# A change to a kernel

A Trainium2 kernel in raw Bass. Each change is traced through the code before it is run; then its result is given, and at the end why.

## The inputs

From the reference program:

~~~python
D_MODEL = 1024
BATCH = 1
SEQ = 256
DEPTH = 2
HEAD_DIM = 64
ROT_DIM = HEAD_DIM // 4
ROPE_THETA = 500000.0
EPS = 1e-6
Q_BLOCK = 128
A_HEADS = 4
IDX_HEADS = 8
IDX_DIM = 64
INDEX_TOPK = 256
B_HEADS = 4
MOBA_BLOCK = 256
MOBA_TOPK = 3
MOBA_Q_CHUNK = 16
C_HEADS = 4
C_VDIM = 2 * HEAD_DIM
D_FF = 2816
WIDTH_A = A_HEADS * HEAD_DIM
WIDTH_B = B_HEADS * HEAD_DIM
WIDTH_C = C_HEADS * C_VDIM
MIX_WIDTH = WIDTH_A + WIDTH_B + WIDTH_C
IN_SPLITS = (A_HEADS * HEAD_DIM, HEAD_DIM, HEAD_DIM, IDX_HEADS * IDX_DIM, IDX_DIM, IDX_HEADS,
             B_HEADS * HEAD_DIM, B_HEADS * HEAD_DIM, B_HEADS * HEAD_DIM,
             C_HEADS * 2 * HEAD_DIM, C_HEADS * 2 * HEAD_DIM, C_HEADS * C_VDIM,
             D_MODEL, D_MODEL, D_MODEL)
IN_WIDTH = sum(IN_SPLITS)
SSD_EXPAND = 2
SSD_D_INNER = SSD_EXPAND * D_MODEL
SSD_HEAD_DIM = 64
SSD_HEADS = SSD_D_INNER // SSD_HEAD_DIM
SSD_GROUPS = 4
SSD_HPG = SSD_HEADS // SSD_GROUPS
SSD_STATE = 128
SSD_CONV = 4
SSD_CHUNK = 128
def setup_inputs(seed=0):
    out = dict(first_inputs(seed))
    for name, value in second_inputs(seed + 1).items():
        if name != "x":
            out[name + "_2"] = value
    return out
def setup_inputs(seed=0):
    import zlib
    import numpy as np
    out = dict(_drawn_inputs(seed))
    spreads = {}
    factors = {'diff_subln_g': 3.215,
     'ln_ffn1_2': 5.673,
     'ln_mix_2': 3.231,
     'conv_b_2': 4.037,
     'ssd_norm_2': 19.364,
     'q_lora_norm_2': 8.0,
     'kv_lora_norm_2': 8.0,
     'q_norm_2': 8.0,
     'k_norm_2': 8.0,
     'ln_ffn2_2': 6.806,
     'd_skip_2': 8.0}
    for name, (base, spread) in spreads.items():
        noise = np.random.default_rng([zlib.crc32(name.encode()), seed]).standard_normal(out[name].shape)
        drawn = base * np.exp(spread * noise) if base else spread * noise
        out[name] = __import__('jax').numpy.asarray(drawn.astype(out[name].dtype))
    for name, factor in factors.items():
        out[name] = (out[name] * factor).astype(out[name].dtype)
    return out
~~~

## The kernel

This version passes the check below. Parts that the changes do not touch are left out, as marked.

~~~python
import concourse.bass as bass
from concourse import mybir
import numpy as np
import contextlib
F32 = mybir.dt.float32
F32R = mybir.dt.float32r
I32 = mybir.dt.int32
ALU = mybir.AluOpType
ACT = mybir.ActivationFunctionType
AX = mybir.AxisListType
T, DM, DF = 256, 1024, 2816
NP = DF // 256
NS, NR = 3, 3
# ... lines 14 to 22 left out
NCONST = 840
FFN = [(_w, _i) for _i in range(NP) for _w in ("g", "u")] + [("d", _i) for _i in range(NP)]
UP_AT = {i: FFN.index(("u", i)) for i in range(NP)}
# ... lines 26 to 34 stand in the diff
        ("gate1", 1), ("z", 4), ("z", 5), ("z", 6), ("z", 7)]
PHASES = []
for _l in range(2):
    PHASES += [("ffn", _l, 0), ("mix1", _l, 0), ("ffn", _l, 1)]
for _l in range(2):
    PHASES += [("ffn", _l, 2), ("mix2", _l, 0), ("ffn", _l, 3)]
# ... lines 41 to 53 left out
    def then_inc(self, sem, n):
        return self
class Lane:
# ... lines 57 to 60 left out
    def done(self, *name):
        self.n += 1
        if name:
            assert self.eng is not None or name not in self.names, name
            self.names[name] = self.n
        return self.sem, 1
    def also(self, *name):
        self.names[name] = self.n
    def last(self):
        return self.sem, self.n
    def wait_ge(self, sem, n):
        if self.held.get(id(sem), 0) < n:
            self.held[id(sem)] = n
            if self.eng is not None:
                self.eng.wait_ge(sem, n)
    def matmul(self, o, l, r, start, stop):
        return self.eng.matmul(o, l, r, start=start, stop=stop) if self.eng else Said()
    def transpose(self, o, v, ident):
        return self.eng.transpose(o, v, ident) if self.eng else Said()
    def activation(self, o, v, f, **kw):
        return self.eng.activation(o, v, f, **kw) if self.eng else Said()
    def tensor_tensor(self, o, a, b, op):
        return self.eng.tensor_tensor(o, a, b, op) if self.eng else Said()
# ... lines 84 to 111 left out
        self.before, self.after = [[] for _ in range(n)], [[] for _ in range(n)]
        self.asked = []
    def add(self, step, where, what, key=None, nbanks=0, bufs=()):
        t = Task(what, key, nbanks, bufs)
        (self.before if where == 0 else self.after)[step].append(t)
# ... lines 117 to 130 left out
    S = Steps(33)
    add = S.add
# ... lines 133 to 158 left out
    for kind, x, s, nm, tn, av in HEADS1:
        k = 1 if kind == "c" else 2
        pt = tuple((m + i) % 3 for i in range(k))
        before = [key for key, _ in had][-2:-1]
        last = [key for key, own in had if set(own) & set(pt)][-1:]
# ... lines 164 to 181 left out
    S = Steps(54)
    add = S.add
# ... lines 184 to 199 left out
    at = {}
    for s, (kind, j) in enumerate(mix2_tiles()):
# ... lines 202 to 248 left out
    for kind, j in MIX2:
# ... lines 250 to 253 left out
    last, n, out = {b: -1 for b in range(4, 8)}, 0, {}
    order = [("cq", 0), ("dkv", 0)]
    for kind, j in MIX2:
# ... lines 257 to 268 left out
def build(nc, I, consts, out, phases=PHASES):
# ... lines 270 to 273 left out
    def sb(name, shape, dt, off=None):
        size = (int(np.prod(shape[1:])) * mybir.dt.size(dt) + 31) // 32 * 32
        if off is None:
            off = where[0]
            where[0] += size
        return nc.alloc_sbuf_tensor_at(name, shape, dt, offset=1152 + off)
    PE, SC, VE, GP, SP = (Lane(sem(n)) for n in ("pe_done", "act_done", "dve_done", "pool_done", "sp_done"))
    known = {}
    def at(*name):
        return known[name] if known else (PE.sem, 1)
    ST = sb("ST", [128, NS, 2048], F32)
    WH = sb("WH", [128, NR, 2048], F32R)
    WL = sb("WL", [128, NR, 2048], F32R)
# ... lines 287 to 291 left out
    RL = sb("RL", [128, 16, T], F32R)
    C = sb("C", [128, NCONST], F32)
    GC = sb("GC", [128, 4, 128], F32)
    RBC = sb("RBC", [128, T], F32)
    SM = sb("SM", [128, 320], F32)
    QKG = sb("QKG", [128, 2, 6, 64], F32)
    RC1, RS1 = sb("RC1", [128, 2, 16], F32), sb("RS1", [128, 2, 16], F32)
    RC2, RS2 = sb("RC2", [128, 2, 64], F32), sb("RS2", [128, 2, 64], F32)
    ARENA = where[0]
    PS = ctx.enter_context(nc.psum_tensor("PS", [128, 8, 512], F32))
    def ar(name, shape, off, dt=F32):
        return sb(name, shape, dt, ARENA + off)
# ... lines 304 to 315 left out
    POS, POF = ar("POS", [128, 4], 11264, I32), ar("POF", [128, 4], 11296)
    ANG = [ar("ANG0", [128, 3, 2, 8], 11328), ar("ANG1", [128, 3, 2, 32], 11520)]
    GS = [ar(f"GS{i}", [128, 2, T], a)[:, :, :] for i, a in enumerate((79872, 18432))]
# ... lines 319 to 326 stand in the diff
    TH += [XHL[:, 4 * i:4 * i + 4].rearrange("p k a t -> p (k a t)") for i in range(2)]
    UM = TS[2][:, 0:512]
    G3 = ar("G3", [128, 3, 2, DM], 0)
# ... lines 330 to 381 left out
    plan, T0 = [], []
# ... lines 383 to 426 left out
        for kind, j in MIX2:
# ... lines 428 to 446 left out
    for kind, l, j in phases:
        T0.append(len(plan))
        if kind == "ffn":
            plan_ffn(l, j)
        elif kind == "mix1":
            plan_mix1(l)
# ... lines 453 to 459 stand in the diff
    s_st = [sem(f"st{i}_landed") for i in range(NS)]
    s_cut = {i: [sem(f"tile{i}_part{j}_landed") for j in range(n)] for i, n in CUT.items()}
    s_gain, s_x = sem("gains_landed"), [sem("x0_landed"), sem("x1_landed")]
# ... lines 463 to 466 left out
    landed, rounds = {}, [0] * NS
    for i, (k, cols, pieces) in enumerate(plan):
        if i not in CUT:
            rounds[i % NS] += 16 * len(pieces)
            landed[i] = (s_st[i % NS], rounds[i % NS])
# ... lines 472 to 497 left out
        kind, l, j = phases[p]
# ... lines 499 to 510 left out
    TURNS = {"qi": (0, 0, 4, QTI), "ki": (1, 384, 1, KTI), "qa": (1, 0, 2, QTA), "ka": (1, 256, 1, KTA),
             "qb": (0, 0, 2, QTB), "kb": (0, 256, 2, KTB), "qc": (1, 0, 4, QTC), "kc": (0, 0, 4, KTC)}
    HEADS = {"misc": (1, 5, ((0, 4, 0), (4, 1, 1))), "qkb": (0, 8, ((0, 4, 2), (4, 4, 3))), "qc": (1, 8, ((0, 8, 4),)),
# ... lines 514 to 527 left out
        kind = phases[p - 1][0]
        return T0[p - 1] + (DOWN + NP - 1 if kind == "ffn" else OUT0[kind] + 1 + 2 * h)
    freed = {}
    def clear(*banks):
        for b in banks:
            if b in freed:
                PE.wait_ge(*at(*freed[b]))
    def turn_x(e, p, own, h):
        src = X if not own else MG if phases[p][0] == "mix1" else M1
        for k in range(4 * h, 4 * h + 4):
            b = XBANKS[own][k]
            clear(b)
            for t in range(2):
                if own:
# ... lines 542 to 545 left out
            m.then_inc(*e.done("xt", p, own, k))
            freed[b] = ("xl", p, own, k)
    def turn_gains(e, gi, b):
# ... lines 549 to 551 left out
        freed[b] = ("gc", gi)
    def r_row(e, p, b):
        clear(b)
        e.wait_ge(*at("rr", p))
        for t in range(2):
# ... lines 557 to 578 stand in the diff
            if tile not in CUT:
# ... lines 580 to 599 stand in the diff
            if p == 0 and s == 18:
                e.wait_ge(s_const, NCONSTS)
                for gi in range(1, 4):
# ... lines 603 to 605 left out
            for k in range(8):
# ... lines 607 to 612 left out
                for f in range(2):
                    e.matmul(PS[:, b + f, :], wh[:, k, of(f)], XHL[:, k, :, :].rearrange("p a t -> p (a t)"), k == 0, False)
                for f in range(2):
                    m = e.matmul(PS[:, b + f, 0:256], wl[:, k, of(f)], XH[:, k, :], False, k == 7)
            m.then_inc(*e.done("tile", tile))
            freed[b] = freed[b + 1] = ("us" if what == "u" else "gs", p, i)
            if s == 2:
                r_row(e, p, 3)
    def wide(e, tile, hi, lo, ks, banks, first, last, cols, off=0):
        wh, wl = view(WH, tile), view(WL, tile)
        for k in ks:
            for t in range(2):
                o, w = PS[:, banks[t], 0:cols], slice(off, off + cols)
                e.matmul(o, hi[:, k, of(t)], wh[:, k - ks[0], w], k == first, False)
# ... lines 627 to 629 left out
    def first_tile(e, p, banks, cols):
        for k in range(4):
# ... lines 632 to 634 left out
            wh, wl = view(WH, T0[p]), view(WL, T0[p])
# ... lines 636 to 641 left out
    def square_out(e, p, s):
# ... lines 643 to 645 left out
        wh, wl = view(WH, tile), view(WL, tile)
# ... lines 647 to 670 left out
    def tensor_task1(e, p, w):
        what, key, banks = w.what, w.key, w.banks
        first = p == 1
        clear(*banks)
        if what == "tr":
            name, c0 = key
            u, a, n, _ = TURNS[name]
# ... lines 678 to 690 left out
        elif what == "sc":
# ... lines 692 to 695 left out
            for hh in range(2):
                m = tensor_qk(e, banks[hh], hh, q[:, x], k[:, 0 if kind == "a" else x])
                m.then_inc(*e.done("sc", p, key, hh))
                freed[banks[hh]] = ("least", p, key, hh)
        elif what == "tn":
            e.wait_ge(*at("nm", p, key))
            for hh in range(len(banks)):
                for q in range(3):
                    m = e.transpose(PS[:, banks[hh], of(q)], SB[:, w.bufs[0][hh], of(q)], ident)
                m.then_inc(*e.done("tn", p, key, hh))
                freed[banks[hh]] = ("pt", p, key, hh)
        elif what == "av":
            kind, x = key
            b = banks[0]
            for hh, j in enumerate(w.bufs[1]):
                e.wait_ge(*at("pt", p, key, hh))
# ... lines 712 to 734 left out
    def tensor_mix1(e, p):
        for s in range(33):
# ... lines 737 to 758 left out
            elif s < 27:
# ... lines 760 to 762 left out
                for n in range(2):
                    banks = (4 * br + 2 * n, 4 * br + 2 * n + 1)
                    clear(*banks)
                    for t in range(2):
                        for k in range(2):
                            wh, wl, c = view(WH, tile), view(WL, tile), 2 * br + k
# ... lines 769 to 775 left out
            elif s < 29:
                n, banks = s - 27, (4, 5) if s == 27 else (6, 7)
                clear(*banks)
                wh, wl = view(WH, tile), view(WL, tile)
# ... lines 780 to 796 left out
    def tensor_task2(e, p, w):
# ... lines 798 to 909 left out
        elif what == "hy":
# ... lines 911 to 913 left out
            for pr in range(2):
                b, ch = banks[pr], 2 * key + pr
                for h in range(2):
                    hh = 2 * pr + h
# ... lines 918 to 930 left out
    def tensor_mix2(e, p):
        seen = {}
        for s in range(54):
# ... lines 934 to 941 left out
            if kind in ("xbc", "z"):
                b = banks[0]
                clear(b)
                wh, wl = view(WH, tile), view(WL, tile)
# ... lines 946 to 994 left out
            elif kind == "ssd":
# ... lines 996 to 1004 left out
                for t in range(2):
                    freed[banks[t]] = ("g", p, t, j)
# ... lines 1007 to 1010 left out
    def tensor_program(e):
        freed.clear()
# ... lines 1013 to 1016 left out
        for p, (kind, l, j) in enumerate(phases):
            if kind == "ffn":
# ... lines 1019 to 1021 left out
            else:
                tensor_mix2(e, p)
# ... lines 1024 to 1030 stand in the diff
        e.activation(WH[:, i % NR, a:n], ST[:, i % NS, a:n], ACT.Copy).then_inc(*e.done("hi", i))
    def weights_hi_part(e, i, j):
        m = plan[i][0] * plan[i][1] // CUT[i]
        e.wait_ge(s_cut[i][j], 16)
        e.activation(WH[:, i, j * m:(j + 1) * m], ST[:, i, j * m:(j + 1) * m], ACT.Copy).then_inc(*e.done("hi", i, j))
    def gains_at(p):
        kind, l, j = phases[p]
        return rows["norm_g" if kind == "mix1" or kind == "ffn" and j < 2 else
                    "ln_mix" if kind == "mix2" else ("ln_ffn1", "ln_ffn2")[j - 2]][0]
    def split_x_hi(e, p, own, h):
        if p or own:
            e.wait_ge(*at("tile", x_left(p, own, h)))
        if not own:
            e.wait_ge(*at("gc", gains_at(p)))
        for k in range(4 * h, 4 * h + 4):
            e.wait_ge(*at("xt", p, own, k))
            e.activation(XH[:, k, :], PS[:, XBANKS[own][k], 0:256], ACT.Copy,
                         scale=0.5 if own else gain(p, k)).then_inc(*e.done("xh", p, own, k))
# ... lines 1049 to 1056 left out
    def scalar_tables(e):
        e.wait_ge(*at("le"))
        e.activation(LE, LE, ACT.Exp).then_inc(*e.done("lexp"))
        for blk, (RC, RS, nf) in enumerate(((RC1, RS1, 8), (RC2, RS2, 32))):
            e.wait_ge(*at("angle", blk))
# ... lines 1062 to 1076 stand in the diff
            for i in range(NP):
                if s == UP_AT[i] + 1:
                    e.wait_ge(*at("tile", t0 + UP_AT[i]))
                    e.wait_ge(*at("gs", p, i))
                    e.activation(EB[:, :, :], PS[:, 6:8, 256:512], ACT.Copy).then_inc(*e.done("ub", p, i))
                if s == GATE_AT[i] + 1:
                    e.wait_ge(*at("tile", t0 + GATE_AT[i]))
                    if i:
                        e.wait_ge(*at("us", p, i - 1))
                    e.activation(EB[:, :, :], PS[:, 4:6, 256:512], ACT.Copy).then_inc(*e.done("gb", p, i))
            if s == 0 and p == 0:
                split_x_hi(e, p, "", 1)
                for j in range(CUT[1]):
# ... lines 1090 to 1103 stand in the diff
                    split_x_hi(e, p + 1, "", 0)
            else:
                weights_hi(e, t0 + s + 2)
# ... lines 1107 to 1114 stand in the diff
                if s == max(UP_AT[i] + 1, 3):
                    e.wait_ge(*at("gg", p, i))
# ... lines 1117 to 1124 stand in the diff
        if j == 0:
            split_x_hi(e, p, "o", 1)
        if j == 3 and p + 1 < len(phases):
            split_x_hi(e, p + 1, "", 0)
    def scalar_task1(e, p, w):
        what, key, banks = w.what, w.key, w.banks
        l = phases[p][1]
        if what == "ev":
# ... lines 1133 to 1144 left out
            e.activation(o[:, 0, 0:cols], PS[:, b, 0:cols], ACT.Copy, scale=RR[:, 0:1]).then_inc(*e.done("ev", p, name, 0))
# ... lines 1146 to 1152 left out
        elif what == "tr":
            name, c0 = key
            _, _, n, o = TURNS[name]
            m = min(2, n - c0)
            e.wait_ge(*at("tr", p, name, c0))
            e.activation(o[:, c0:c0 + m, :], PS[:, banks[0], 0:m * 256].rearrange("p (c t) -> p c t", c=m),
                         ACT.Copy).then_inc(*e.done("turned", p, name, c0))
        elif what == "hn":
            u, nh, _ = HEADS[key]
# ... lines 1162 to 1175 left out
        elif what == "ex":
            for hh in range(2):
                i = w.bufs[0][hh]
                e.wait_ge(*at("least", p, key, hh))
# ... lines 1180 to 1183 left out
        elif what == "nm" and key[0] != "c":
            e.wait_ge(*at("ri", p, key))
            for i in w.bufs[0]:
                for t, (_, c) in enumerate(TILES):
                    e.activation(SB[:, i, c], SB[:, i, c], ACT.Copy, scale=RI[:, 2 * i + t:2 * i + t + 1]).then_inc(*e.done())
            e.also("nm", p, key)
        elif what == "tn":
            if w.bufs[3]:
                e.wait_ge(*at("av", p, w.bufs[3]))
            for hh, b in enumerate(banks):
                e.wait_ge(*at("tn", p, key, hh))
                e.activation(PT[:, w.bufs[1][hh], :], PS[:, b, 0:384], ACT.Copy).then_inc(*e.done("pt", p, key, hh))
        elif what == "av":
            kind, x = key
            e.wait_ge(*at("av", p, key))
            if kind == "c":
                e.activation(OC[:, :, x * 128:(x + 1) * 128], PS[:, banks[0], 0:256].rearrange("p (t e) -> p t e", t=2),
                             ACT.Copy).then_inc(*e.done("oc", p, x))
            else:
                c = 2 * (kind == "b") + x
                e.activation(RH[:, c, :], PS[:, banks[0], 0:256], ACT.Copy).then_inc(*e.done("oh", p, c))
# ... lines 1205 to 1233 left out
    def scalar_task2(e, p, w):
# ... lines 1235 to 1237 left out
        if what == "ev":
# ... lines 1239 to 1242 left out
            e.activation(o[:, 0, 0:cols], PS[:, b, 0:cols], ACT.Copy, scale=RR[:, 0:1]).then_inc(*e.done("ev", p, key, 0))
# ... lines 1244 to 1288 left out
        elif what == "uq":
            b = MIX2B["uq", key][0]
            e.wait_ge(*at("tile", T0[p] + MIX2T.index(("uq", key))))
            e.wait_ge(*at("r12", p))
            e.activation(QB[:, 0, key, :], PS[:, b, 0:384], ACT.Copy, scale=R12[:, 0:1]).then_inc(*e.done("uq", p, key, 0))
# ... lines 1294 to 1320 left out
        elif what == "tq":
# ... lines 1322 to 1325 left out
            else:
                e.wait_ge(*at("tile", T0[p] + MIX2T.index(("uq", 3))))
            e.wait_ge(*at("tq", p, key, 0))
            e.activation(QNT[:, i2], two[0], ACT.Copy).then_inc(*e.done("qt", p, key, 0))
            e.wait_ge(*at("tq", p, key, 1))
            e.activation(KNT[i2][:, :, :], two[1], ACT.Copy, scale=GKQ[:, l:l + 1]).then_inc(*e.done("qt", p, key, 1))
            e.wait_ge(*at("tq", p, key, 2))
            e.activation(QRT[:, i2], PS[:, banks[2], :].rearrange("p (h t) -> p h t", h=2), ACT.Copy).then_inc(*e.done("qt", p, key, 2))
# ... lines 1334 to 1341 left out
        elif what == "tn":
            for h in range(2):
# ... lines 1344 to 1348 left out
                e.activation(PT2[:, h, :], PS[:, banks[h], 0:384], ACT.Copy).then_inc(*e.done("pt", p, key, h))
        elif what == "av":
            for h in range(2):
                e.wait_ge(*at("av", p, key, h))
                e.activation(RH[:, 8 + 2 * key + h, :], PS[:, banks[h], 0:256],
                             ACT.Copy).then_inc(*e.done("oh", p, 2 * key + h))
        elif what in ("gate2", "gate1"):
            b = MIX2B[what, key][0]
            e.wait_ge(*at("tile", T0[p] + MIX2T.index((what, key)) + 1))
# ... lines 1358 to 1364 left out
        elif what == "gb":
# ... lines 1366 to 1368 left out
            e.activation(BTK[:, :], PS[:, banks[0], 0:128], ACT.Copy).then_inc(*e.done("btk", p, key))
        elif what == "gs":
# ... lines 1371 to 1373 left out
            e.activation(STT[key % 2][:, :], PS[:, banks[0], :], ACT.Copy).then_inc(*e.done("st", p, key))
        elif what == "ha":
# ... lines 1376 to 1378 left out
            for hh in range(4):
                for c in range(2):
                    v = ME[i][:, hh, c, :]
                    e.activation(v, v, ACT.Relu, scale=-1.0, bias=PAC[:, c, 4 * key + hh:4 * key + hh + 1]).then_inc(*e.done())
# ... lines 1383 to 1395 left out
    def scalar_mix2(e, p):
        for s in range(54):
# ... lines 1398 to 1404 left out
            weights_hi(e, T0[p] + s + 2)
# ... lines 1406 to 1415 left out
    def scalar_program(e):
        e.wait_ge(*at("eps"))
        e.activation(EPSC, EPSC, ACT.Copy).then_inc(*e.done("eps1"))
# ... lines 1419 to 1422 left out
        for p, (kind, l, j) in enumerate(phases):
            if kind == "ffn":
                scalar_ffn(e, p)
            elif kind == "mix1":
                scalar_mix1(e, p)
            else:
                scalar_mix2(e, p)
# ... lines 1430 to 1436 stand in the diff
    def weights_lo_part(e, i, j):
        m = plan[i][0] * plan[i][1] // CUT[i]
        c = slice(j * m, (j + 1) * m)
        e.wait_ge(*at("hi", i, j))
        e.tensor_tensor(WL[:, i, c], ST[:, i, c], WH[:, i, c].bitcast(F32), ALU.subtract).then_inc(*e.done("lo", i, j))
        if j == CUT[i] - 1:
            e.also("lo", i)
    def split_x_lo(e, p, own, h):
        for k in range(4 * h, 4 * h + 4):
            e.wait_ge(*at("xh", p, own, k))
            e.stt(XL[:, k, :], PS[:, XBANKS[own][k], 0:256], 0.5 if own else gain(p, k), XH[:, k, :].bitcast(F32),
                  ALU.mult, ALU.subtract).then_inc(*e.done("xl", p, own, k))
# ... lines 1449 to 1461 left out
    def vector_tables(e):
# ... lines 1463 to 1468 left out
        for blk, inv in enumerate((const("inv1"), const("inv2"))):
# ... lines 1470 to 1475 left out
            e.tensor_scalar(N, N, MAGIC, None, ALU.subtract).then_inc(*e.done())
# ... lines 1477 to 1483 left out
    def vector_tables_end(e):
        e.wait_ge(*at("lexp"))
        for l in range(2):
            e.tensor_tensor(LNEG[:, l:l + 1], LE[:, 2 * l + 1:2 * l + 2], LE[:, 2 * l:2 * l + 1],
                            ALU.subtract).then_inc(*e.done())
        e.wait_ge(*e.last())
        for l in range(2):
            e.tensor_scalar(LNEG[:, l:l + 1], LNEG[:, l:l + 1], float(LAM0[l]), None, ALU.subtract).then_inc(*e.done("lam", l))
        for blk, (RC, RS, nf) in enumerate(((RC1, RS1, 8), (RC2, RS2, 32))):
            e.wait_ge(*at("cos", blk))
            e.tensor_scalar(RS[:, :, 0:nf], RS[:, :, nf:2 * nf], -1.0, None, ALU.mult).then_inc(*e.done())
            e.tensor_copy(RC[:, :, nf:2 * nf], RC[:, :, 0:nf]).then_inc(*e.done("rope_tables", blk))
    def residual(e, p, t, n, b):
        e.wait_ge(*at("o", p, t, n))
# ... lines 1498 to 1507 stand in the diff
        e.stt(x, PS[:, MBANK[name], :], f, x, ALU.mult, ALU.add).then_inc(*e.done(*done))
    def add_um(e, p, t, n):
        x = X[:, t, half(n)]
        e.tensor_tensor(x, x, UM, ALU.add).then_inc(*e.done("xu", p, t, n))
    def vector_ffn(e, p):
        t0 = T0[p]
        for s in range(len(FFN)):
# ... lines 1515 to 1521 stand in the diff
                    e.tensor_tensor(GS[i % 2], GS[i % 2], RBC[:, :].unsqueeze(1).to_broadcast([128, 2, T]),
                                    ALU.mult).then_inc(*e.done("gg", p, i))
                if s == GATE_AT[i] + 1:
                    e.wait_ge(*at("gb", p, i))
                    e.wait_ge(*e.last())
                    e.tensor_tensor(GS[i % 2], PS[:, 4:6, 0:256], EB[:, :, :], ALU.add).then_inc(*e.done("gs", p, i))
            if s == 0:
                split_x_lo(e, p, "", 1)
# ... lines 1530 to 1541 stand in the diff
                row_end(e, p, 3)
            for i in range(NP):
# ... lines 1544 to 1554 stand in the diff
                for gi in range(1, 4):
                    gains_end(e, gi, gi - 1)
                vector_tables_end(e)
# ... lines 1558 to 1583 stand in the diff
        l = phases[p][1]
        h4 = U[u][:, :, 0:nh * 64].rearrange("p t (h d) -> p t h d", d=64)
        e.wait_ge(*at("hr", p, key))
# ... lines 1587 to 1605 left out
    def vector_task1(e, p, w):
        what, key, banks = w.what, w.key, w.banks
        l = phases[p][1]
# ... lines 1609 to 1668 left out
        elif what == "mask":
            e.wait_ge(*e.last())
            e.tensor_scalar(MK[:, :], ISC[:, :], TAKEN, 1.0, ALU.is_equal, ALU.subtract).then_inc(*e.done())
            e.wait_ge(*e.last())
            e.stt(MK[:, :], MK[:, :], -NEG, CM, ALU.mult, ALU.add).then_inc(*e.done())
        elif what == "sc":
# ... lines 1675 to 1679 left out
            for hh in range(2):
                i = w.bufs[0][hh]
                e.wait_ge(*at("sc", p, key, hh))
# ... lines 1683 to 1686 left out
        elif what == "nm":
            kind, x = key
            i0, i1 = w.bufs[0]
            for i, hh in ((i0, 0), (i1, 1)):
                e.wait_ge(*at("ex", p, key, hh))
# ... lines 1692 to 1705 left out
        elif what == "av" and key[0] != "c":
            c = 2 * (key[0] == "b") + key[1]
            e.wait_ge(*at("oh", p, c))
            e.tensor_tensor(RL[:, c, :], PS[:, banks[0], 0:256], RH[:, c, :].bitcast(F32),
                            ALU.subtract).then_inc(*e.done("ol", p, c))
# ... lines 1711 to 1716 left out
        elif what == "ft":
            c = 4 + key
            e.wait_ge(*at("oh", p, c))
            e.stt(RL[:, c, :], PS[:, banks[0], 0:256], SUBG[:, l:l + 1], RH[:, c, :].bitcast(F32), ALU.mult,
                  ALU.subtract).then_inc(*e.done("ol", p, c))
# ... lines 1722 to 1737 left out
    def vector_mix1(e, p):
        for s in range(33):
# ... lines 1740 to 1753 left out
            if 25 <= s < 29:
                br = min(s - 25, 2)
                for n in range(2) if s < 27 else (s - 27,):
                    for t in range(2):
# ... lines 1758 to 1761 left out
                        if br == 2:
                            e.wait_ge(*at("m1", p, t, n))
# ... lines 1764 to 1766 left out
    def rotate(e, o, v, c, s, t1, t2):
        e.tensor_tensor(t1, v, c, ALU.mult).then_inc(*e.done())
        e.tensor_tensor(t2[..., 0:32], v[..., 32:64], s[..., 0:32], ALU.mult).then_inc(*e.done())
        e.tensor_tensor(t2[..., 32:64], v[..., 0:32], s[..., 32:64], ALU.mult).then_inc(*e.done())
        e.wait_ge(*e.last())
        e.tensor_tensor(o, t1, t2, ALU.add).then_inc(*e.done())
# ... lines 1773 to 1807 left out
    def vector_task2(e, p, w):
# ... lines 1809 to 1818 left out
        elif what == "lora":
            c = key
            e.wait_ge(*at("lh", p, c))
            e.stt(RL[:, c, :], PS[:, banks[0], 0:256], pcol[:, 120 + c:121 + c], RH[:, c, :].bitcast(F32), ALU.mult,
                  ALU.subtract).then_inc(*e.done("ll", p, c))
# ... lines 1824 to 1908 left out
        elif what == "tq":
# ... lines 1910 to 1921 left out
            for q, o in enumerate((QBL[:, :, key, 128:256], kr)):
                e.tensor_tensor(o, PS[:, banks[2], q * 256:q * 256 + 256].rearrange("p (t c) -> p t c", t=2),
                                QRT[:, i2, q, :].bitcast(F32).rearrange("p (t c) -> p t c", t=2),
                                ALU.subtract).then_inc(*e.done("ql", p, key, 2) if q else e.done())
# ... lines 1926 to 1947 left out
        elif what == "av":
            for h in range(2):
                hd = 2 * key + h
                e.wait_ge(*at("oh", p, hd))
                e.tensor_tensor(RL[:, 8 + hd, :], PS[:, banks[h], 0:256], RH[:, 8 + hd, :].bitcast(F32),
                                ALU.subtract).then_inc(*e.done("ol", p, hd))
        elif what == "mla":
            b = MIX2B["mla", key][0]
            for t in range(2):
                v = M1[:, t, half(key)]
                e.wait_ge(*at("tile", T0[p] + MIX2T.index(("mla", key)) + 1))
                e.wait_ge(*at("gate2", p, key, t))
                e.stt(v, v, 1.0, PS[:, b + t, :], ALU.add, ALU.mult).then_inc(*e.done("mla", p, key, t))
        elif what == "zg":
            b = MIX2B["z", key][0]
            v = PS[:, b, :].rearrange("p (f t) -> p f t", f=2)
            e.wait_ge(*at("tile", T0[p] + MIX2T.index(("z", key))))
# ... lines 1965 to 2003 left out
        elif what == "gated":
            for ch in (2 * key, 2 * key + 1):
                e.wait_ge(*at("yh", p, ch))
                e.stt(RL[:, ch, :], XB[:, ch, :], gcol("ssd_norm", 16 * l + ch), RH[:, ch, :].bitcast(F32), ALU.mult,
                      ALU.subtract).then_inc(*e.done("yl", p, ch))
# ... lines 2009 to 2056 left out
        for p, (kind, l, j) in enumerate(phases):
# ... lines 2058 to 2063 left out
    def pool_task1(e, p, w):
# ... lines 2065 to 2076 left out
        elif what == "hm":
            u, nh, _ = HEADS[key]
# ... lines 2079 to 2090 left out
    def pool_mix1(e, p):
        for s in range(33):
# ... lines 2093 to 2098 left out
            if s == 26:
                for n in range(2):
                    for t in range(2):
                        e.wait_ge(*at("g", p, 1, t, n))
                        e.tensor_tensor(MG[:, t, half(n)], MG[:, t, half(n)], G3[:, 1, t, half(n)],
                                        ALU.add).then_inc(*e.done("m1", p, t, n))
    def pool_task2(e, p, w):
# ... lines 2106 to 2155 left out
        elif what == "gated":
# ... lines 2157 to 2164 left out
            else:
                e.also("sqs", p, key)
    def pool_mix2(e, p):
# ... lines 2168 to 2170 left out
        e.also("pad", p)
        for s in range(54):
            for w in MIX2S.before[s]:
                pool_task2(e, p, w)
            for w in MIX2S.after[s]:
                pool_task2(e, p, w)
# ... lines 2177 to 2197 stand in the diff
    def pair_sums(e, p, i):
        a21, a11, a22, a12, s1, s3, s2, s4 = (H8[i][:, of(j)] for j in range(8))
        e.wait_ge(*at("m", p, i))
        e.tensor_tensor(s1, a21, a22, ALU.add).then_inc(*e.done("s1", p, i))
        e.tensor_tensor(s3, a11, a21, ALU.subtract).then_inc(*e.done())
        e.wait_ge(*at("s1", p, i))
        e.tensor_tensor(s2, s1, a11, ALU.subtract).then_inc(*e.done("s2", p, i))
# ... lines 2205 to 2229 stand in the diff
                pool_ffn(e, p)
            elif kind == "mix1":
                pool_mix1(e, p)
            else:
                pool_mix2(e, p)
    def load_tile(e, i):
        k, cols, pieces = plan[i]
# ... lines 2237 to 2244 stand in the diff
    def load_part(e, i, j):
        k, cols, pieces = plan[i]
        m = k // CUT[i]
        o = ST[:, i % NS, 0:k * cols].rearrange("p (k c) -> p k c", c=cols)
# ... lines 2249 to 2280 left out
    def load_decay(e, p, l, n):
# ... lines 2282 to 2287 left out
        if n == 2:
            e.wait_ge(*at("tile", T0[p] + MIX2T.index(("mla", 1)) + 1))
# ... lines 2290 to 2328 left out
    for lane, _ in programs:
        known.update({name: (lane.sem, n) for name, n in lane.names.items()})
    with ctx:
        with nc.Block() as block:
            @block.sync
            def _(e):
# ... lines 2335 to 2337 left out
            def _(e):
# ... lines 2339 to 2341 left out
            def _(e):
# ... lines 2343 to 2345 left out
            def _(e):
# ... lines 2347 to 2349 left out
            def _(e):
# ... lines 2351 to 2375 left out
~~~

## The check

Each version is built for the chip and then run in the instruction-level simulator with its race detector on. The run must end, and the outputs must be finite and agree with the reference within bounds. A version can fail by a data race, a semaphore race, a deadlock, NaN or inf, wrong values, a read of memory that it has not written, or a refusal by the build. The simulator fills memory that was never written with NaN and refuses most reads of bytes that still belong to an earlier tile.

## Change 1, to the kernel above

~~~diff
--- before.py
+++ after.py
@@ -26,9 +26,13 @@
 GATE_AT = {i: FFN.index(("g", i)) for i in range(NP)}
 DOWN = 2 * NP
 HIDDEN_AT = [max(UP_AT[i] + 1, 3) for i in range(NP - 1)] + [UP_AT[NP - 1] + 2]
-PRODUCTS = (("m1", 0, "q", 1, 0), ("m2", 2, "q", 3, 1), ("m3", 6, "q", 2, 3), ("m6", 5, "t", 2, 6), ("m5", 3, "t", 0, 4),
-            ("m7", 4, "t", 1, 5), ("m4", 1, "t", 3, 2))
-MBANK = {_n: _b for _n, _, _, _, _b in PRODUCTS}
+PLAIN = (0, 10)
+SUMMED = [_i for _i in range(NP) if _i not in PLAIN]
+SEVEN = (("m1", 0, "q", 1), ("m2", 2, "q", 3), ("m3", 6, "q", 2), ("m6", 5, "t", 2), ("m5", 3, "t", 0), ("m7", 4, "t", 1),
+         ("m4", 1, "t", 3))
+EIGHT = (("m2", 1, "q", 1), ("m2", 3, "q", 3), ("m3", 1, "q", 0), ("m3", 3, "q", 2), ("c22", 0, "q", 0), ("c22", 2, "q", 2),
+         ("m4", 0, "q", 1), ("m4", 2, "q", 3))
+MBANK = {"m1": 0, "m6": 6, "m5": 4, "m7": 5, "m2": 1, "m3": 3, "c22": 7, "m4": 2}
 MIX2 = [("xbc", 0), ("uq", 0), ("gate2", 0), ("uq", 1), ("uq", 2), ("ukv", 0), ("uq", 3), ("ukv", 1), ("xbc", 1),
         ("xbc", 2), ("gate2", 1), ("xbc", 3), ("xbc", 4), ("xbc", 5), ("xbc", 6), ("xbc", 7), ("xbc", 8), ("xbc", 9),
         ("xbc", 10), ("xbc", 11), ("mla", 0), ("mla", 1), ("z", 0), ("z", 1), ("z", 2), ("gate1", 0), ("z", 3),
@@ -319,8 +323,10 @@
     EB = ar("EB", [128, 2, T], 81920)
     HPLACE = [R2 + 3584 * (8 - i) if i < 9 else ARENA + 32768 + 3584 * (10 - i) for i in range(NP)]
     H8 = [sb(f"H8_{i}", [128, 1024], F32, a)[:, :] for i, a in enumerate(HPLACE)]
-    HL = [sb(f"HL{i}", [128, 1024], F32R, a)[:, 128:] for i, a in enumerate(HPLACE)]
-    HH = [ar(f"HH{i}", [128, 896], 40448 + 3584 * i, F32R)[:, :] for i in range(NP)]
+    HQ = [H8[i][:, 128:640] if i in PLAIN else H8[i][:, 0:512] for i in range(NP)]
+    HN = [512 if i in PLAIN else 896 for i in range(NP)]
+    HL = [sb(f"HL{i}", [128, 1024], F32R, a)[:, 128:128 + HN[i]] for i, a in enumerate(HPLACE)]
+    HH = [ar(f"HH{i}", [128, 896], 40448 + 3584 * i, F32R)[:, 0:HN[i]] for i in range(NP)]
     TS = [ar(f"TS{i}", [128, 2048], 8192 * i)[:, :] for i in range(3)]
     TL = [ar(f"TL{i}", [128, 2048], 8192 * i, F32R)[:, :] for i in range(3)]
     TH = [ar("TH0", [128, 2048], 24576, F32R)[:, :]]
@@ -453,7 +459,7 @@
         else:
             plan_mix2(l)
     NT = len(plan)
-    SUMMED = {T0[p] + DOWN + i: (p, i) for p, (kind, _, _) in enumerate(phases) if kind == "ffn" for i in range(NP)}
+    SUMS = {T0[p] + DOWN + i: (p, i) for p, (kind, _, _) in enumerate(phases) if kind == "ffn" for i in SUMMED}
     def view(W, i):
         k, cols, _ = plan[i]
         return W[:, i % NR, 0:k * cols].rearrange("p (k c) -> p k c", c=cols)
@@ -557,22 +563,26 @@
             m = e.matmul(PS[:, b, of(t)], RR[:, t:t + 1].to_broadcast([128, 128]), ident, True, True)
         m.then_inc(*e.done("rrow", p))
         freed[b] = ("rbc", p)
-    def tensor_product(e, p, i, name, a, kind, c, b):
-        tile = T0[p] + DOWN + i
+    def tensor_product(e, p, i, name, a, kind, c, begun):
+        tile, b = T0[p] + DOWN + i, MBANK[name]
         c = slice(c * 512, (c + 1) * 512)
         if kind == "q":
             wh, wl = WH[:, tile % NR, c], WL[:, tile % NR, c]
         else:
-            wh, wl = TH[i % 3][:, c], TL[i % 3][:, c]
+            n = SUMMED.index(i) % 3
+            wh, wl = TH[n][:, c], TL[n][:, c]
             e.wait_ge(*at("tl", p, i))
         e.wait_ge(*at("hl", p, i))
-        if i == 0:
+        first = b not in begun
+        if first:
             clear(b)
+            begun.add(b)
         fh, fl = HH[i][:, of(a)], HL[i][:, of(a)]
-        e.matmul(PS[:, b, :], fh, wh, i == 0, False)
+        e.matmul(PS[:, b, :], fh, wh, first, False)
         e.matmul(PS[:, b, :], fh, wl, False, False)
         return e.matmul(PS[:, b, :], fl, wh, False, i == NP - 1)
     def tensor_ffn(e, p):
+        begun = set()
         for s, (what, i) in enumerate(FFN):
             tile = T0[p] + s
             wh, wl = view(WH, tile), view(WL, tile)
@@ -580,20 +590,22 @@
                 e.wait_ge(*at("lo", tile))
             if what == "d":
                 if i < NP - 2:
-                    for name, a, kind, c, b in PRODUCTS:
-                        m = tensor_product(e, p, i, name, a, kind, c, b)
+                    for name, a, kind, c in EIGHT if i in PLAIN else SEVEN:
+                        m = tensor_product(e, p, i, name, a, kind, c, begun)
                     m.then_inc(*e.done("tile", tile))
                 elif i == NP - 2:
                     e.wait_ge(*at("lo", tile + 1))
-                    for name, a, kind, c, b in PRODUCTS:
+                    for group in MBANK:
                         for j in (i, i + 1):
-                            m = tensor_product(e, p, j, name, a, kind, c, b)
-                        m.then_inc(*e.done(name, p))
-                        if name == "m3":
+                            for name, a, kind, c in EIGHT if j in PLAIN else SEVEN:
+                                if name == group:
+                                    m = tensor_product(e, p, j, name, a, kind, c, begun)
+                        m.then_inc(*e.done(group, p))
+                        if group == "m3":
                             e.also("tile", tile)
-                            e.also("tile", tile + 1)
-                    freed.update({0: ("um", p), 1: ("x", p, 1, 1), 2: ("x", p, 0, 1), 3: ("x3", p), 4: ("x", p, 1, 0),
-                                  5: ("x7", p), 6: ("um", p)})
+                    e.also("tile", tile + 1)
+                    freed.update({0: ("um", p), 1: ("x", p, 1, 1), 2: ("x", p, 0, 1), 3: ("x", p, 1, 0), 4: ("x5", p),
+                                  5: ("x7", p), 6: ("um", p), 7: ("x", p, 0, 0)})
                     if p + 1 < len(phases):
                         turn_x(e, p + 1, "", 0)
                 continue
@@ -1024,7 +1036,7 @@
     def weights_hi(e, i):
         if i >= NT:
             return
-        a, n = 512 if i in SUMMED else 0, plan[i][0] * plan[i][1]
+        a, n = 512 if i in SUMS else 0, plan[i][0] * plan[i][1]
         if i >= NR:
             e.wait_ge(*at("tile", i - NR))
         e.wait_ge(*landed[i])
@@ -1062,15 +1074,16 @@
             e.activation(RS[:, :, nf:2 * nf], ANG[blk][:, 0], ACT.Sin).then_inc(*e.done("sin", blk))
             e.activation(RC[:, :, 0:nf], ANG[blk][:, 2], ACT.Sin, scale=-1.0, bias=HALFPI).then_inc(*e.done("cos", blk))
     def sums_hi(e, p, i):
+        n = SUMMED.index(i)
         e.wait_ge(*at("ts", p, i))
-        if i in (1, 2):
+        if n in (1, 2):
             e.wait_ge(*at("tile", T0[p] + UP_AT[NP - 1]))
-        elif i > 2:
-            e.wait_ge(*at("tile", T0[p] + DOWN + i - 3))
-        e.activation(TH[i % 3], TS[i % 3], ACT.Copy).then_inc(*e.done("th", p, i))
+        elif n > 2:
+            e.wait_ge(*at("tile", T0[p] + DOWN + SUMMED[n - 3]))
+        e.activation(TH[n % 3], TS[n % 3], ACT.Copy).then_inc(*e.done("th", p, i))
     def hidden_hi(e, p, i):
-        e.wait_ge(*at("s4", p, i))
-        e.activation(HH[i], H8[i][:, 128:], ACT.Copy).then_inc(*e.done("hh", p, i))
+        e.wait_ge(*at("m" if i in PLAIN else "s4", p, i))
+        e.activation(HH[i], H8[i][:, 128:128 + HN[i]], ACT.Copy).then_inc(*e.done("hh", p, i))
     def scalar_ffn(e, p):
         t0 = T0[p]
         for s in range(len(FFN)):
@@ -1090,14 +1103,11 @@
                     weights_hi_part(e, 1, j)
                 weights_hi(e, 2)
                 rms(e, p)
-            elif s == DOWN:
-                sums_hi(e, p, 1)
-                weights_hi(e, t0 + s + 2)
             elif s == len(FFN) - 2:
-                weights_hi(e, t0 + s + 2)
                 e.wait_ge(*at("m1", p))
                 e.wait_ge(*at("tile", t0 + DOWN + NP - 3))
                 e.activation(UM, PS[:, MBANK["m1"], :], ACT.Copy, scale=0.5).then_inc(*e.done("uv", p))
+                weights_hi(e, t0 + s + 2)
             elif s == len(FFN) - 1:
                 weights_hi(e, t0 + s + 2)
                 if p + 1 < len(phases):
@@ -1107,8 +1117,8 @@
                 if s == 0:
                     split_x_hi(e, p, "", 1)
                     rms(e, p)
-            if s == DOWN - 2:
-                sums_hi(e, p, 0)
+            if s + 1 - DOWN in SUMMED and s < len(FFN) - 2:
+                sums_hi(e, p, s + 1 - DOWN)
             if p == 0 and s == 17:
                 scalar_tables(e)
             for i in range(NP):
@@ -1117,8 +1127,6 @@
                     e.activation(GS[i % 2], GS[i % 2], ACT.Silu).then_inc(*e.done("silu", p, i))
                 if s == HIDDEN_AT[i] + 2:
                     hidden_hi(e, p, i)
-            if DOWN <= s < len(FFN) - 2:
-                sums_hi(e, p, s + 2 - DOWN)
     def scalar_tail(e, p, s):
         j = s - OUT0[phases[p][0]]
         weights_hi(e, T0[p] + s + 2)
@@ -1430,7 +1438,7 @@
     def weights_lo(e, i):
         if i >= NT:
             return
-        a, n = 512 if i in SUMMED else 0, plan[i][0] * plan[i][1]
+        a, n = 512 if i in SUMS else 0, plan[i][0] * plan[i][1]
         e.wait_ge(*at("hi", i))
         e.tensor_tensor(WL[:, i % NR, a:n], ST[:, i % NS, a:n], WH[:, i % NR, a:n].bitcast(F32),
                         ALU.subtract).then_inc(*e.done("lo", i))
@@ -1498,10 +1506,11 @@
         e.tensor_tensor(X[:, t, half(n)], PS[:, b, :], X[:, t, half(n)], ALU.add).then_inc(*e.done("x", p, t, n))
     def sums_lo(e, p, i):
         e.wait_ge(*at("th", p, i))
-        e.tensor_tensor(TL[i % 3], TS[i % 3], TH[i % 3].bitcast(F32), ALU.subtract).then_inc(*e.done("tl", p, i))
+        n = SUMMED.index(i) % 3
+        e.tensor_tensor(TL[n], TS[n], TH[n].bitcast(F32), ALU.subtract).then_inc(*e.done("tl", p, i))
     def hidden_lo(e, p, i):
         e.wait_ge(*at("hh", p, i))
-        e.tensor_tensor(HL[i], H8[i][:, 128:], HH[i].bitcast(F32), ALU.subtract).then_inc(*e.done("hl", p, i))
+        e.tensor_tensor(HL[i], H8[i][:, 128:128 + HN[i]], HH[i].bitcast(F32), ALU.subtract).then_inc(*e.done("hl", p, i))
     def add_product(e, p, name, t, n, f, *done):
         e.wait_ge(*at(name, p))
         x = X[:, t, half(n)]
@@ -1515,7 +1524,7 @@
             for i in range(NP):
                 if s == UP_AT[i] + 1:
                     e.wait_ge(*at("ub", p, i))
-                    e.tensor_tensor(H8[i][:, 0:512], PS[:, 6:8, 0:256], EB[:, :, :], ALU.add).then_inc(*e.done("us", p, i))
+                    e.tensor_tensor(HQ[i], PS[:, 6:8, 0:256], EB[:, :, :], ALU.add).then_inc(*e.done("us", p, i))
                 if s == max(UP_AT[i] + 1, 3):
                     e.wait_ge(*at("rbc", p))
                     e.wait_ge(*at("gs", p, i))
@@ -1530,12 +1539,10 @@
             if s == 0 and p == 0:
                 for j in range(CUT[1]):
                     weights_lo_part(e, 1, j)
-            if s == DOWN:
-                sums_lo(e, p, 1)
-            if s < len(FFN) - 1:
+            if s < len(FFN) - 2:
                 weights_lo(e, t0 + s + 2)
-            if s == DOWN - 2:
-                sums_lo(e, p, 0)
+            if s + 1 - DOWN in SUMMED:
+                sums_lo(e, p, s + 1 - DOWN)
             if s == 1:
                 rms_end(e, p)
             if s == 2:
@@ -1544,11 +1551,9 @@
                 if s == HIDDEN_AT[i]:
                     e.wait_ge(*at("silu", p, i))
                     e.wait_ge(*at("un", p, i))
-                    e.tensor_tensor(H8[i][:, 0:512], GS[i % 2], H8[i][:, 0:512], ALU.mult).then_inc(*e.done("m", p, i))
+                    e.tensor_tensor(HQ[i], GS[i % 2], HQ[i], ALU.mult).then_inc(*e.done("m", p, i))
                 if s == HIDDEN_AT[i] + 2:
                     hidden_lo(e, p, i)
-            if DOWN <= s < len(FFN) - 2:
-                sums_lo(e, p, s + 2 - DOWN)
             if p == 0 and s == 16:
                 vector_tables(e)
             if p == 0 and s == 18:
@@ -1558,26 +1563,30 @@
             if s == len(FFN) - 1:
                 e.wait_ge(*at("uv", p))
                 add_um(e, p, 1, 1)
+                e.wait_ge(*at("m6", p))
                 e.wait_ge(*e.last())
-                add_product(e, p, "m2", 1, 1, 0.5, "x", p, 1, 1)
-                add_product(e, p, "m3", 1, 0, 0.5, "x3", p)
-                e.wait_ge(*at("m6", p))
                 e.stt(UM, PS[:, MBANK["m6"], :], 0.5, UM, ALU.mult, ALU.add).then_inc(*e.done("um", p))
                 e.wait_ge(*e.last())
                 add_um(e, p, 1, 0)
                 add_um(e, p, 0, 0)
                 e.wait_ge(*at("xu", p, 1, 0))
-                add_product(e, p, "m5", 1, 0, -0.5, "x", p, 1, 0)
+                add_product(e, p, "m5", 1, 0, -0.5, "x51", p)
                 e.wait_ge(*at("xu", p, 0, 0))
                 add_product(e, p, "m5", 0, 0, -0.5, "x5", p)
                 e.wait_ge(*e.last())
-                add_product(e, p, "m7", 0, 0, 0.5, "x", p, 0, 0)
+                add_product(e, p, "m7", 0, 0, 0.5, "x70", p)
+                e.wait_ge(*at("xu", p, 1, 1))
+                add_product(e, p, "m2", 1, 1, 0.5, "x", p, 1, 1)
+                e.wait_ge(*at("x51", p))
+                add_product(e, p, "m3", 1, 0, 0.5, "x", p, 1, 0)
                 e.wait_ge(*at("xu", p, 0, 1))
                 add_product(e, p, "m7", 0, 1, 0.5, "x7", p)
+                e.wait_ge(*at("x70", p))
+                add_product(e, p, "c22", 0, 0, 0.5, "x", p, 0, 0)
                 if p + 1 < len(phases):
                     split_x_lo(e, p + 1, "", 0)
                 e.wait_ge(*at("x7", p))
-                add_product(e, p, "m4", 0, 1, -0.5, "x", p, 0, 1)
+                add_product(e, p, "m4", 0, 1, 0.5, "x", p, 0, 1)
                 weights_lo(e, t0 + s + 2)
     def head_muls(e, p, key):
         u, nh, gains = HEADS[key]
@@ -2177,21 +2186,19 @@
     def pool_ffn(e, p):
         t0 = T0[p]
         for s in range(len(FFN)):
-            for i in range(NP - 1):
-                if s == HIDDEN_AT[i]:
+            for n, i in enumerate(SUMMED):
+                if s == DOWN - 3 + i + (n > 2):
+                    tile_sums(e, p, i)
+            for i in range(NP):
+                if s == UP_AT[i] + 1:
                     scale_up(e, p, i)
-                if s == HIDDEN_AT[i] + 1:
+                if s == HIDDEN_AT[i] + 1 and i in SUMMED:
                     pair_sums(e, p, i)
-            if DOWN - 2 <= s < len(FFN) - 2:
-                tile_sums(e, p, s + 2 - DOWN)
-            if s == DOWN:
-                scale_up(e, p, NP - 1)
-            if s == HIDDEN_AT[NP - 1]:
-                pair_sums(e, p, NP - 1)
+        weights_lo(e, t0 + len(FFN))
         e.wait_ge(*at("um", p))
         add_um(e, p, 0, 1)
     def scale_up(e, p, i):
-        h = H8[i][:, 0:512].rearrange("p (k t) -> p k t", k=2)
+        h = HQ[i].rearrange("p (k t) -> p k t", k=2)
         e.wait_ge(*at("us", p, i))
         e.wait_ge(*at("rbc", p))
         e.tensor_tensor(h, h, RBC[:, :].unsqueeze(1).to_broadcast([128, 2, T]), ALU.mult).then_inc(*e.done("un", p, i))
@@ -2205,25 +2212,25 @@
         e.wait_ge(*at("s2", p, i))
         e.tensor_tensor(s4, a12, s2, ALU.subtract).then_inc(*e.done("s4", p, i))
     def tile_sums(e, p, i):
-        tile = T0[p] + DOWN + i
+        tile, n = T0[p] + DOWN + i, SUMMED.index(i)
         q = [ST[:, tile % NS, j * 512:(j + 1) * 512] for j in range(4)]
-        t1, t2, t4 = TS[i % 3][:, 0:512], TS[i % 3][:, 1024:1536], TS[i % 3][:, 1536:2048]
+        t1, t2, t4 = (TS[n % 3][:, j * 512:(j + 1) * 512] for j in (0, 2, 3))
         e.wait_ge(*landed[tile])
-        if i > 2:
-            e.wait_ge(*at("tile", tile - 3))
-        elif i == 2:
+        if n > 2:
+            e.wait_ge(*at("tile", T0[p] + DOWN + SUMMED[n - 3]))
+        elif n == 2:
             e.wait_ge(*at("m", p, NP - 2))
         elif p == 0:
             e.wait_ge(*at("gt", 3))
             e.wait_ge(*at("cos", 1))
             e.wait_ge(*at("rope_tables", 1))
-        e.tensor_tensor(TS[i % 3][:, 0:1024].rearrange("p (a c) -> p a c", a=2),
+        e.tensor_tensor(TS[n % 3][:, 0:1024].rearrange("p (a c) -> p a c", a=2),
                         ST[:, tile % NS, 512:1536].rearrange("p (a c) -> p a c", a=2),
                         q[0].unsqueeze(1).to_broadcast([128, 2, 512]), ALU.subtract).then_inc(*e.done("t1", p, i))
         e.wait_ge(*at("t1", p, i))
         e.tensor_tensor(t2, q[2], t1, ALU.add).then_inc(*e.done("t2", p, i))
         e.wait_ge(*at("t2", p, i))
-        e.tensor_tensor(t4, t2, q[3], ALU.subtract).then_inc(*e.done("ts", p, i))
+        e.tensor_tensor(t4, q[3], t2, ALU.subtract).then_inc(*e.done("ts", p, i))
     def pool_program(e):
         for p, (kind, l, j) in enumerate(phases):
             if kind == "ffn":
@@ -2237,8 +2244,8 @@
         o = ST[:, i % NS, 0:k * cols].rearrange("p (k c) -> p k c", c=cols)
         if i >= NS:
             e.wait_ge(*at("lo", i - NS))
-            if i - NS in SUMMED:
-                e.wait_ge(*at("ts", *SUMMED[i - NS]))
+            if i - NS in SUMS:
+                e.wait_ge(*at("ts", *SUMS[i - NS]))
         for w, c0 in pieces:
             n = w.shape[1]
             e.dma_start(o[:, :, c0:c0 + n], w.rearrange("(k p) c -> p k c", p=128)).then_inc(s_st[i % NS], 16)
~~~

### Trace

1. Hunks in order.
- Constants: `PRODUCTS` becomes `SEVEN` and `EIGHT`; `PLAIN = (0, 10)`, `SUMMED` = 1..9; `MBANK` names eight banks, 7 being new.
- Buffers: `HQ`, `HN`, and narrower `HL`/`HH` views for tiles 0 and 10.
- `SUMMED` dictionary renamed `SUMS`, only i = 1..9.
- `tensor_product`: TH/TL slot is now `SUMMED.index(i) % 3`; start flag by `begun`.
- `tensor_ffn`: EIGHT or SEVEN; last two tiles grouped by `MBANK` order; `freed` gains bank 7; `also("tile", tile + 1)` moves past the loop.
- `weights_hi`/`weights_lo`: test on `SUMS`.
- `sums_hi`, `sums_lo`, `tile_sums`: slot n in place of i; t4 sign flips.
- `hidden_hi`, `hidden_lo`: width `HN`, wait on "m" for plain tiles.
- ACT, DVE and Pool schedules of the sums move; `weights_lo(t0+33)` goes to Pool.
- Tail additions reordered; `c22` added, m4 factor +0.5.
- `load_tile` uses `SUMS`.

2. Numbers. NP = 2816/256 = 11. FFN has 33 steps; DOWN = 22; UP_AT[i] = 2i+1; HIDDEN_AT[i] = max(2i+2, 3) up to i = 9, and HIDDEN_AT[10] = 23.

3. Hidden views. For i = 0, HQ is columns 128:640 of `H8_0` and HL is columns 128:640 of `HL0`, two 1024-wide tensors on the same bytes; HH is 0:512. EIGHT uses a = 0..3, so `of(a)` is taken to reach column 512 at most (the definition of `of` is left out; its other uses show width 128). For i = 1, HL is 128:1024 and a runs to 6, column 896. HL overwrites the same columns that hidden_lo reads elementwise, as its lines did. In bounds.

4. Start flags. Is every bank cleared exactly once? Tile 0 runs EIGHT: m2 twice (bank 1; first start True, then False), m3 bank 3, c22 bank 7, m4 bank 2. Tile 1 runs SEVEN: m1 bank 0, m6 bank 6, m5 bank 4, m7 bank 5 begin there. All outputs are the full 512 columns of a bank, and the start matmul covers the whole bank, so the Trainium skill's rule that the first matmul clears a whole bank's bits harms no second group. The stop flag matters only for i = 10; m1, m5, m6 and m7 never carry it, and the skill states that the last flag has no observable effect. `clear(7)` waits on freed[7], set to ("us", p, 10) by the last "u" tile when its bank pair is 6, 7, as the UB reads of `PS[:, 6:8, ...]` show. Fine.

5. Deadlock of the new schedules. Pool runs tile_sums at s = 19+i+(n>2): i=1 at 20, 2 at 21, 3 at 22, 4 at 24, 9 at 29. tile_sums(3) has n=2 and waits `at("m", p, NP - 2)`: DVE makes m(9) at s=20 from un(9), which Pool emits at s=20, earlier. scale_up(10) falls at s=22, after tile_sums(3), and needs us(10) from DVE at s=22; ahead of that on DVE stand only weights_lo(23) and earlier work. tile_sums(4) waits tile DOWN+1, whose tl(1) DVE makes at s=22 from th(1) on ACT at s=22. tile_sums(9) (n=8) waits tile DOWN+6. No cycle shows.

6. Pool's `weights_lo(e, t0 + len(FFN))`. It waits ("hi", t0+33), which ACT makes at s=31 after waiting tile t0+30, so WL's slot is free transitively. It stands before the wait on "um", and ACT's s=31 needs only m1, tile 30 and the load, so nothing there depends on Pool's later work. Subtracting two SBUF operands is legal on GpSimd. DVE now skips s=31 and takes t0+34 at s=32, so each tile is made once.

7. WH reuse at t0+34: ACT waits tile DOWN+9, recorded at m3. After m3, tile 9's remaining product is m4 with kind "t", which reads TH/TL and not WH. Tile 10's c22 and m4 do read WH, but `also("tile", tile + 1)` now follows m4. Closed.

8. Slots of TH, TL and TS. `n = SUMMED.index(i) % 3`: i=1 gives 0, i=2 gives 1, i=3 gives 2; i=7 gives 0, i=8 gives 1, and i=9 gives 8 % 3 = 2. Under the earlier numbering i=9 sat in slot 0, i=10 in slot 1 and i=8 in slot 2. Does anything else name slot 2? The kept line `UM = TS[2][:, 0:512]` does. TS[2] and TL[2] are both `ar(..., 8192 * i)`, so UM is also bytes 16384..18431 of the arena, that is, TL[2][:, 0:512].

9. Who writes UM, and after what? ACT at s = 31:
`e.wait_ge(*at("m1", p))`, `e.wait_ge(*at("tile", t0 + DOWN + NP - 3))`, then `e.activation(UM, PS[:, MBANK["m1"], :], ...)`.
The second wait is for tile DOWN+8. That covers slot 2 only if i=8 is its last user. The last user is now i=9.

10. Who still reads TL[2][:, 0:512]? At i = NP-2 = 9 the tensor loop runs groups m1, m6, m5, m7, m2, m3, c22, m4. In group m5, j=9: SEVEN holds ("m5", 3, "t", 0), so c = 0:512 and `wl = TL[2][:, 0:512]`; the line `e.matmul(PS[:, b, :], fh, wl, False, False)` reads it. m5 is issued after m1 and m6. The inc named m1 comes from the last m1 matmul, which is j=9, since tile 10 has no m1.

So once m1 completes, ACT may write UM while m6 runs (three matmuls of 512 columns) and before or during m5's read of the same bytes. Does any earlier wait on ACT stop it? ACT's steps up to s=31 wait for tiles up to DOWN+8, th/hh inputs and loads; none waits for m5 or tile DOWN+9. The wait of weights_hi(t0+33) is for tile t0+30 and stands after the activation.

11. Could the order be implied from the other side? PE, on m5, waits `at("tl", p, 9)` and `at("hl", ...)`, both done before; it does not wait on "uv". So neither engine orders the pair. The DVE write `e.stt(UM, ...)` after m6 has the same gap: it waits m6, "uv" and its own last, none of which covers m5. Correct values would need m5 to read the low parts of tile 9's sums before UM replaces them; with UM there, m5 would be wrong too, but the conflict itself exists on every schedule.

12. Remaining places. The tail's chained additions: m2 after the wait on xu(1,1), m3 after x51, c22 after x70, m4 after x7; each names its producer. UM's second addition waits on m6 and last. add_um(0,1) on Pool waits um. Frees for banks 3, 4 and 7 name the last readers ("x",1,0), x5, ("x",0,0). Arena users of the next phase are left out, so they are not judged.

13. Weighing. The schedule and waits close without a cycle, and operands are legal. The fault is the slot renumbering: tile 9's sums moved into slot 2, whose first 512 columns are UM, while the wait at UM's write still names tile DOWN+8. PE's read of TL[2][:, 0:512] in m5 and ACT's UM write are unordered in the very first FFN phase. The forecast is a data race, with wrong values as a secondary effect behind it.

Verdict before the run: it fails with a data race (chance of passing: 4 in 100).

### Result

The version failed with a data race.

~~~text
RaceCondition: Single-core race (core 0)
WRITE(TS2_111) without proper synchronization with prior op READ(TS2_111) which is Activation instruction #107, but this WRITE is only synchronized with Activation instructions through #106.
Prior Instruction I-1519 : ACT Activation wait:S[pool_done]>=74 out=[dt.float32r@XHL_52_set+2048:[[4096, 128], [1, 2048]]] in=[dt.float32@TS2_111_set:[[2048, 128], [1, 2048]], 0, 1, 0] func=ActivationFunctionType.Copy  update:S[act_done]++1
Current Instruction I-1521 : ACT Activation wait:S[pe_done]>=45 out=[dt.float32@TS2_111_set:[[2048, 128], [1, 512]]] in=[dt.float32@PS_set:[[4096, 128], [1, 512]], 0, 0.5, 0] func=ActivationFunctionType.Copy  update:S[act_done]++1
~~~

## Trying a fix

Steps 8 to 10 found it: #107, prior I-1519, is `sums_hi` of tile 9 reading TS2; I-1521 is the `UM` write. "m5" supplies the missing order: its tile 9 matmuls wait for "tl", hence "th". Moving `UM` would risk left-out arena users.

~~~diff
--- before.py
+++ after.py
@@ -1106,5 +1106,5 @@
             elif s == len(FFN) - 2:
                 e.wait_ge(*at("m1", p))
-                e.wait_ge(*at("tile", t0 + DOWN + NP - 3))
+                e.wait_ge(*at("m5", p))
                 e.activation(UM, PS[:, MBANK["m1"], :], ACT.Copy, scale=0.5).then_inc(*e.done("uv", p))
                 weights_hi(e, t0 + s + 2)
~~~

Completion of m5 orders the `UM` write after tile 9's ACT read, DVE split and PE read of the first 512 columns of slot 2; tile 8 and m1 come earlier on PE. No PE step up to m5 waits for "uv" or the following `weights_hi`, so no cycle appears. m6, m7 and m4 read other quarters of `TL`. Remaining risks are a hidden race in the reordered tail or in left-out arena users. Chance of passing: 83 in 100.

The patched version stopped with an error in the simulator.

~~~text
RuntimeError: Attempt to read from psum tensor PS but that data is in the middle of an accumulation group. 
~~~

### A second try, on top of the first

The first race is no longer reported, and a fault that it hid now shows. The message names PS but no bank or instruction. `tensor_product` ends a group only where `i == NP - 1`. Under the change tile 10 runs `EIGHT`, which holds no m1, m5, m6 or m7, so banks 0, 4, 5 and 6 get their last matmuls from tile 9 with stop False. The `UM` copy of bank 0 is the first read of such a bank in this tail, so it is the likely one. The same slip shows the other way in m2, m3, c22 and m4: each runs twice on tile 10, and the first run stops the group that the second continues. Step 4 dismissed the flag by hardware effect. The repair must stop exactly the last product of each bank.

~~~diff
--- before.py
+++ after.py
@@ -581,5 +581,6 @@
         e.matmul(PS[:, b, :], fh, wh, first, False)
         e.matmul(PS[:, b, :], fh, wl, False, False)
-        return e.matmul(PS[:, b, :], fl, wh, False, i == NP - 1)
+        uses = [(j, t[1]) for j in (NP - 2, NP - 1) for t in (EIGHT if j in PLAIN else SEVEN) if t[0] == name]
+        return e.matmul(PS[:, b, :], fl, wh, False, (i, a) == uses[-1])
     def tensor_ffn(e, p):
         begun = set()
~~~

The last pairs are (9, 0) for m1, (9, 5) for m6, (9, 3) for m5, (9, 4) for m7, (10, 3) for m2 and m3, and (10, 2) for c22 and m4. Each of the eight banks is therefore stopped once, at its last matmul, before the increment that its readers wait for. No matmul or wait is added. A race in the reordered tail or a wrong product sign could still be hidden behind the simulator's stop. Chance of passing: 84 in 100.

The patched version passed the check.

The pass confirms both edits together; no run tested the stop edit without the wait, and the patched version was not run on a chip. For the check the patch cures both faults, and the wait also orders the `UM` write after tile 9's m5 read. The stop edit changes only a flag that has no observable effect on a chip, so it serves the check alone. "Must stop exactly the last product" is stricter than the message: no run shows the check refusing the earlier stops on m2, m3, c22 and m4. "Steps 8 to 10 found it" claims too much: they found the shared slot but named PE's read, not ACT's.

## Why change 1 failed

Deciding rule of the check, from the first message: a compute write must be ordered by a wait or an explicit drain after the earlier read of the same bytes, even on one engine such as ACT. Before the change tile 8 was the last user of `TS[2]`, so the wait on tile DOWN+8 protected `UM`. After it, the wait on m1 was not enough: PE's `at("lo", tile + 1)` before m1 follows a `hi` copy that ACT issues at s = 30 ahead of `sums_hi(9)`.

Second rule, from the second message: the simulator refuses a read of PSUM inside an accumulation group, so in this kernel the last matmul into each bank before it is read needs stop. Before the change all seven products ran on tile 10, once each, so `i == NP - 1` marked that matmul. On the chip, the Trainium skill's PSUM page says, the last flag has no observable effect, and a synchronised read in mid-group is allowed; this rule is the check's.

On a chip. This kernel was not run on a chip.

The trace in hindsight. The forecast of a data race was right. Steps 8 and 9 decided it. Steps 10 and 11 then followed PE's m5 read of `TL[2]` against the `UM` write; that pair is unordered in the failing code, but the message names ACT's own read in `sums_hi(9)`, which the trace did not mention. The run stopped there, so the m5 pair was never reported; in the patched version the wait on m5 orders both.

Step 4 was wrong for the check: it saw that m1, m5, m6 and m7 never carry the stop flag and passed over it because of what the hardware does, while the simulator refuses the read. Step 5's absence of a cycle is borne out for the patched version, which ran to the end. Step 3 rested on the left-out `of`, and step 12 left the next phase's arena users open.

To carry over, for the check. When a change renumbers which tile uses which rotating slot, look up every fixed alias of a slot, and check that the waits before the alias's write still cover the slot's last user, for the check its same-engine reads included. When it changes which tile is the last to feed a PSUM bank, see that the stop flag, which the check asks for, moves with it.
